# Two modulated transformer layers with attention, gated linear attention and feed-forward

A Trainium2 kernel in raw Bass, and a series of changes to it. Each change is traced through the code, then its result is given.

The kernel runs `DEPTH` = 2 layers over `T` = 640 token columns, with the residual stream in `XT`, the normalized input in `HT`, the projections in `ZT` and `V`, and shared scratch in `WORK`. The sync queue streams weights into the four slots of `RING`, and the tensor engine multiplies into the four pairs of PSUM banks called `pair(0)` to `pair(3)`. The Activation queue computes squares, roots and exponentials, and the Vector queue drains PSUM, normalizes, masks scores, carries the linear-attention states and gates the results. Each of these four queues runs its own loop over the layers, and semaphore counts offset by the layer number `l` order the queues. `Chain` counts a queue's own steps, `gemm_free` guards the reuse of PSUM pairs, and `slot_freed` with `landed` guards the weight slots.

## The inputs

The reference program's inputs, by name, type and shape:

~~~text
x_prompt: float32 [1, 128, 1024]
x_sample: float32 [1, 512, 1024]
cache_a_k: float32 [1, 2, 256, 2, 64]
cache_a_v: float32 [1, 2, 256, 2, 64]
cache_c_k: float32 [1, 2, 256, 4, 2, 32]
cache_c_v: float32 [1, 2, 256, 4, 64]
state_hgrn: float32 [1, 2, 2, 4, 64, 64]
state_gla: float32 [1, 2, 2, 4, 32, 64]
c: float32 [1, 1024]
c_ctx: float32 [1024]
w_ada: float32 [2, 1024, 6144]
b_ada: float32 [2, 6144]
norm1_g: float32 [2, 1024]
norm2_g: float32 [2, 1024]
w_in: float32 [2, 1024, 7456]
a_qn_g: float32 [2, 64]
a_kn_g: float32 [2, 64]
c_qn_g: float32 [2, 32]
c_kn_g: float32 [2, 32]
c_lambda: float32 [2, 4, 32]
c_subln_g: float32 [2, 64]
b_lb_logits: float32 [2, 2, 256]
b_norm_g: float32 [2, 64]
d_alpha_w: float32 [2, 2, 16, 128]
d_alpha_b: float32 [2, 2, 128]
d_norm_g: float32 [2, 64]
w_branch: float32 [2, 4, 256, 1024]
w_out: float32 [2, 1024, 1024]
w_up: float32 [2, 1024, 5632]
conv_w: float32 [2, 3, 5632]
conv_b: float32 [2, 5632]
w_down: float32 [2, 2816, 1024]
~~~

## The kernel

This version passes the check below. Parts that the changes do not touch are left out, as marked.

~~~python
from contextlib import ExitStack
import concourse.bass as bass
from concourse import mybir
F32 = mybir.dt.float32
U8 = mybir.dt.uint8
ALU = mybir.AluOpType
ACT = mybir.ActivationFunctionType
AX = mybir.AxisListType
P = 128
D = 1024
KT = D // P
DEPTH = 2
TS, TC = 512, 128
T = TS + TC
NT = T // P
PAST = 256
FF = 2816
FT = FF // P
EPS = 1e-6
LB_FLOOR = 1e-30
SEG = ((0, TS), (TS, T))
Z_COLS = 3360
AQ, BG, CQ, DG, AK, CK, BQ, BFF, BFB, BKF, BKB, DQ, DK, DR, DAB, NZ = 0, 2, 4, 6, 8, 9, 11, 13, 15, 17, 19, 21, 22, 23, 24, 25
DAF = DR
MIXT = 8
V_A, V_C, V_B, V_D, NV = 0, 128, 384, 640, 896
(C_BADA, C_N1, C_N2, C_CB, C_AQ, C_AK, C_CQ, C_CK, C_SUB, C_BN, C_DN, C_AB, C_W0, C_W1, C_W2, C_LB, C_COND, C_LC, C_LAM, NCOL) = (
    0, 48, 56, 64, 108, 109, 110, 111, 112, 113, 114, 115, 117, 161, 205, 249, 257, 273, 276, 404)
N_SLOT = 4
C_ADA1, C_Z, C_ADA2, C_MIX, C_OUT, C_UP, C_DOWN, CHUNKS = 0, 8, 22, 38, 70, 74, 96, 112
SLOT_W = 2048
Z_PLAN = [("q", AQ), ("kv", AK), ("fm", CQ), ("fm", CK), ("tm", V_C), ("silu", BQ), ("tm", V_B), ("ff", BFF),
          ("ff", BFB), ("silu", BG), ("dqk", DQ), ("tm", V_D), ("silu", DG), ("r", DR)]
def z_tiles():
    out = []
    for c, (kind, dst) in enumerate(Z_PLAN):
        if kind == "kv":
            out += [(c, "fm", AK, 0), (c, "tm1", V_A, 1)]
        elif kind == "tm":
            out += [(c, "tm", dst, 0), (c, "tm", dst, 1)]
        elif kind == "r":
            out += [(c, "r", dst, 0)]
        else:
            out += [(c, kind, dst + j, j) for j in range(2)]
    return out
ZT_TILES = z_tiles()
NZT = len(ZT_TILES)
USES_Z = [(NZT + 1) // 2, NZT // 2, 0, 0]
USES_MIX, USES_OUT, USES_UP, USES_DOWN = 16, 2, 11, 2
USES = [u + USES_MIX + USES_OUT + USES_UP + USES_DOWN for u in USES_Z]
N_GEMM = NZT + 64 + 8 + 44 + 8
G_MIX, G_OUT, G_UP, G_DOWN = NZT, NZT + 64, NZT + 72, NZT + 116
STEPS = 4096
QK_TILES = [(AQ, C_AQ, 64), (AQ + 1, C_AQ, 64), (AK, C_AK, 64), (CQ, C_CQ, 32), (CQ + 1, C_CQ, 32),
            (CK, C_CK, 32), (CK + 1, C_CK, 32)]
NQK = len(QK_TILES)
ATT = [(AQ + j, 64 * g, 64, AK, 0, V_A + 64 * g, 64 ** -0.5, 2 * g + j) for j in range(2) for g in range(2)] + \
      [(CQ + h // 2, 64 * (h % 2) + 32 * m, 32, CK + h // 2, 1 + h // 2, V_C + 64 * h, 32 ** -0.5, 4 + 4 * m + h)
       for m in range(2) for h in range(4)]
NU = len(ATT)
GLA = [(BQ, (BKF, BKB), (BFF, BFB), BG, V_B, 64, 1, C_BN), (BQ + 1, (BKF + 1, BKB + 1), (BFF + 1, BFB + 1), BG + 1, V_B + 128, 64, 1, C_BN),
       (DQ, (DK, DK), (DAF, DAB), DG, V_D, 32, 2, C_DN)]
LEVELS = 7
NG = NT * NU
NPASS = 2 * LEVELS + 2
NGRP = sum(g[6] for g in GLA)
NSC = NGRP * (NPASS + 1)
def keys(i):
    return 1 if i == NT - 1 else (TS + PAST) // P
def tail_step(i):
    return NU * (i + 1) + 1
def y_step(i):
    return NU * (i + 1) + 3
class Chain:
    def __init__(self, sem):
        self.sem, self.n, self.base = sem, 0, 0
    def layer(self, l):
        self.l, self.n, self.base = l, 0, l * STEPS
    def mark(self, ins):
        self.n += 1
        ins.then_inc(self.sem, 1)
    def settle(self, eng):
        eng.wait_ge(self.sem, self.base + self.n)
    def enter(self, it, per):
        self.n0, self.per, self.base = self.n, per, self.l * STEPS + it * per
    def leave(self, count):
        assert self.n - self.n0 == self.per, (self.n - self.n0, self.per)
        self.n, self.base = self.n0 + count * self.per, self.l * STEPS
    def end(self, eng):
        assert self.n <= STEPS, self.n
        if self.n < STEPS:
            eng.sem_inc(self.sem, STEPS - self.n)
def build(nc, A, O):
    ctx = ExitStack()
    with ctx:
        def sb(name, shape, dt=F32):
            return ctx.enter_context(nc.sbuf_tensor(name, shape, dt))
        def sem(name):
            return ctx.enter_context(nc.semaphore(name))
        XT = sb("XT", [P, KT, T])
        HT = sb("HT", [P, KT, T])
        RING = sb("RING", [P, N_SLOT, SLOT_W])
        ZT = sb("ZT", [P, NZ, T])
        V = sb("V", [P, NT, NV])
        WORK = sb("WORK", [P, 5120])
        KO = sb("KO", [P, T])
        KOT = sb("KOT", [P, NT, P])
        CONST = sb("CONST", [P, 4 * TS + 6 * P])
        MASK = sb("MASK", [P, NPASS, 64], U8)
        KTC = sb("KTC", [P, 3, PAST])
        VC = sb("VC", [P, 2, V_B])
        ST = sb("ST", [P, 2, 3, NT, 64])
        FIN = sb("FIN", [P, 2, 3, 64])
        COLS = sb("COLS", [P, NCOL])
        MOD = sb("MOD", [P, 48, 2])
        A1 = sb("A1", [P, KT, 2])
        A2 = sb("A2", [P, KT, 2])
        SC = sb("SC", [P, KT, 2])
        SG = sb("SG", [P, 2, KT])
        LBE = sb("LBE", [P, 2, 2, 2])
        LBM = sb("LBM", [P, 2, 2])
        LBF = sb("LBF", [P, 2, 2])
        OML = sb("OML", [P, 2, 2])
        LMS = sb("LMS", [P, 2])
        NLAM = sb("NLAM", [P, 1])
        WAL = sb("WAL", [32, 2, P])
        SUBG = sb("SUBG", [P, 1])
        EPSC = sb("EPSC", [P, 1])
        NMX = sb("NMX", [P, 2, 2])
        SUMS = sb("SUMS", [P, 2, NU])
        RCP = sb("RCP", [P, NU])
        SS = sb("SS", [P, 10])
        DEC = sb("DEC", [P, NT])
        PS = ctx.enter_context(nc.psum_tensor("PS", [P, 4, 1024], F32))
        cosA, sinA, cosC, sinC = (CONST[:, i * TS:(i + 1) * TS] for i in range(4))
        IDENT, ONES, BLK64, BLK32, ROTA, ROTC = (CONST[:, 4 * TS + i * P:4 * TS + (i + 1) * P] for i in range(6))
        LPR = WORK[:, 0:64].rearrange("p (a n) -> p a n", a=2)
        SQ = [WORK[:, 0:T], WORK[:, T:2 * T]]
        RSTD = [WORK[:, 2 * T:3 * T], WORK[:, 3 * T:4 * T]]
        TMP = [WORK[:, 4 * T:5 * T], WORK[:, 5 * T:6 * T]]
        FB = [[WORK[:, (2 * b + h) * T:(2 * b + h + 1) * T] for h in range(2)] for b in range(2)]
        PROB = [WORK[:, 0:768], WORK[:, 768:1536]]
        PROBT = [WORK[:, 1536:2304], WORK[:, 2304:3072]]
        YTOK = WORK[:, 3072:3584]
        OALL = WORK[:, 3584:4352]
        OSQ = WORK[:, 4352:4608]
        SCORE = WORK[:, 0:2560].rearrange("p (g n t) -> p g n t", g=2, n=10)
        SX = WORK[:, 2560:3200]
        QM = [WORK[:, 3200:3520], WORK[:, 3520:3840]]
        KM = [WORK[:, 3840:4480], WORK[:, 4480:5120]]
# ... lines 151 to 156 left out
        lb_shift, lb_exp, lam_sum, lam_exp, small_ready = (sem(n) for n in ("lb_shift", "lb_exp", "lam_sum", "lam_exp", "small_ready"))
        ada_done, mod_ready = sem("ada_done"), sem("mod_ready")
        sq_ready, ms_ready, rstd_ready, h_ready = sem("sq_ready"), sem("ms_ready"), sem("rstd_ready"), sem("h_ready")
        gemm_full = sem("gemm_full")
        gemm_free = [sem(f"gemm_free{i}") for i in range(4)]
        silu_sig, gla_in = sem("silu_sig"), sem("gla_in")
        qk_sq, qk_ms, qk_rstd, qk_normed, qk_rot, qk_done = (sem(f"qk_{n}") for n in ("sq", "ms", "rstd", "normed", "rot", "done"))
        al_full, al_lin, al_log, al_pow, al_ready = (sem(f"al_{n}") for n in ("full", "lin", "log", "pow", "ready"))
        s_full, nmax_ready, p_ready, pt_full, pt_a, pt_b, pv_done = (
            sem(n) for n in ("s_full", "nmax_ready", "p_ready", "pt_full", "pt_a", "pt_b", "pv_done"))
        o_taken, csq_ready, crstd, ytok_ready, yt_full, yt_kept = (
            sem(n) for n in ("o_taken", "csq_ready", "crstd", "ytok_ready", "yt_full", "yt_kept"))
        lvl_ready, sc_full, sc_kept = sem("lvl_ready"), sem("sc_full"), sem("sc_kept")
        ko_ready, ko_turned, ko_kept, ds_full, st_ready = (sem(n) for n in ("ko_ready", "ko_turned", "ko_kept", "ds_full", "st_ready"))
        go_ss, go_rstd, go_y, gy_full, gy_kept = (sem(n) for n in ("go_ss", "go_rstd", "go_y", "gy_full", "gy_kept"))
        gate_ready, mix_done, xo_done = sem("gate_ready"), sem("mix_done"), sem("xo_done")
        centre_ready, g_silu, act_done = sem("centre_ready"), sem("g_silu"), sem("act_done")
        layer_done = sem("layer_done")
        dve, act_ = Chain(sem("dve_step")), Chain(sem("act_step"))
        N_PARAM = 16 * 8
        N_STORE = 16 * 2
        def pair(i):
            return PS[:, i, :]
        def use(n):
            if n < G_MIX:
                return n % 2, n // 2
            return (n - G_MIX) % 4, USES_Z[(n - G_MIX) % 4] + (n - G_MIX) // 4
        def wait_taken(eng, l, n, turns=0):
            p, k = use(n)
            eng.wait_ge(gemm_free[p], l * USES[p] + turns + (k + 1))
        def wait_room(eng, l, n, turns=0):
            p, k = use(n)
            eng.wait_ge(gemm_free[p], l * USES[p] + turns + k)
        def wait_full(eng, l, n, tiles=0):
            eng.wait_ge(gemm_full, l * N_GEMM + tiles + (n + 1))
        def z_index(tile):
            return next(n for n, t in enumerate(ZT_TILES) if t[1] not in ("tm", "tm1") and t[2] == tile)
        Z_OF = [z_index(t) for t in range(NZ) if t not in (BKF, BKF + 1, BKB, BKB + 1, DAB)]
        block = ctx.enter_context(nc.Block())
        @block.sync
        def _(sp):
# ... lines 198 to 205 left out
            with sp.Fori(0, DEPTH) as l:
                def slot_free(i, chunks=0):
                    sp.wait_ge(slot_freed, l * CHUNKS + chunks + (i + 1))
                def part(dst, w, s, k0, k1, col, width):
                    src = w[:, bass.ds(l, 1), k0:k1, bass.ds(col, width)].rearrange("p l k n -> p (l k) n")
                    sp.dma_start(dst, src).then_inc(landed[s], 16)
                def columns(w, s, col, width):
                    dst = RING[:, s, 0:8 * width].rearrange("p (k n) -> p k n", n=width)
                    part(dst[:, 0:4, :], w, s, 0, 4, col, width)
                    part(dst[:, 4:8, :], w, s, 4, 8, col, width)
                def up_chunk(j, s, col):
                    for h in range(2):
                        dst = RING[:, s, 1024 * h:1024 * h + 1024].rearrange("p (k n) -> p k n", n=P)
                        part(dst, w_up, s, 0, 8, col + (h * FF + j * P), P)
# ... lines 220 to 223 left out
                for c in range(14):
                    slot_free(C_Z + c)
                    if c == 0:
                        dst = RING[:, C_Z % 4, :].rearrange("p (k j g d) -> p k j g d", j=2, g=2, d=64)
                        src = w_in[:, bass.ds(l, 1), :, 0:256].rearrange("p l k (g j d) -> p (l k) j g d", g=2, j=2)
                        for j in range(2):
                            for g in range(2):
                                sp.dma_start(dst[:, :, j, g], src[:, :, j, g]).then_inc(landed_q if j else landed[C_Z % 4], 16)
                        continue
                    columns(w_in, (C_Z + c) % 4, 256 * c, 256 if c < 13 else 32)
# ... lines 234 to 254 left out
                with sp.Fori(0, 2) as it:
                    for j in range(8):
                        s = (C_DOWN + j) % 4
                        slot_free(C_DOWN + j, it * 8)
                        k0 = 11 * (j % 2)
                        dst = RING[:, s, 0:11 * P].rearrange("p (k n) -> p k n", n=P)
                        part(dst[:, 0:6, :], w_dn, s, k0, k0 + 6, it * 4 * P + (j // 2) * P, P)
                        part(dst[:, 6:11, :], w_dn, s, k0 + 6, k0 + 11, it * 4 * P + (j // 2) * P, P)
            sp.wait_ge(layer_done, DEPTH)
            sp.dma_start(O["yT"], XT[:]).then_inc(y_stored, 16)
            sp.wait_ge(y_stored, 16)
        @block.gpsimd
        def _(pool):
            pool.dma_start(CONST[:], A["const"]).then_inc(consts_in, 16)
            pool.memset(ST[:], 0.0).then_inc(zero_set, 1)
            pool.memset(WORK[:], 0.0).then_inc(zero_set, 1)
            pool.wait_ge(zero_set, 2)
            pool.dma_start(WORK[:, 0:NPASS * 64], A["mask"]).then_inc(consts_in, 16)
        @block.tensor
        def _(pe):
            pe.wait_ge(consts_in, 32)
            with pe.Fori(0, DEPTH) as l:
                def chunk(i, turns=0):
                    pe.wait_ge(landed[i % N_SLOT], l * (32 * CHUNKS // N_SLOT) + turns * 32 + 32 * (i // N_SLOT + 1))
                def release(ins, first):
                    if first:
                        ins.then_inc(slot_freed, 1)
                def wide(out, lhsT, rhs, start, stop, first=False):
                    release(pe.matmul(out[:, 0:TS], lhsT, rhs[:, 0:TS], start=start, stop=stop), first)
                    return pe.matmul(out[:, TS:T], lhsT, rhs[:, TS:T], start=start, stop=stop)
                def weights(i, width):
                    return RING[:, i % N_SLOT, 0:8 * width].rearrange("p (k n) -> p k n", n=width)
                def ada(first, col, turns):
                    for s in range(4):
                        chunk(first + s, turns)
                        w = weights(first + s, 256)
                        for h in range(2):
                            for k in range(KT):
                                last = pe.matmul(pair(3)[:, bass.ds(turns * 16 + (col + 4 * s + 2 * h), 2)],
                                                 w[:, k, h * P:(h + 1) * P], SC[:, k, :], start=k == 0, stop=k == KT - 1)
                                release(last, h == 0 and k == 0)
                        last.then_inc(ada_done, 1)
                def mean_square(which):
                    for k in range(KT):
                        pe.wait_ge(sq_ready, l * 16 + (8 * which + k + 1))
                        wide(pair(2), ONES, SQ[k % 2], k == 0, k == KT - 1).then_inc(ms_ready, 1)
                with pe.Fori(0, 2) as it:
                    pe.wait_ge(cond_ready, l + 1)
                    ada(C_ADA1, 0, it)
                mean_square(0)
                pe.wait_ge(h_ready, l * 16 + 8)
                for n, (c, kind, dst, j) in enumerate(ZT_TILES):
                    chunk(C_Z + c)
                    fresh = n == 0 or ZT_TILES[n - 1][0] != c
                    if n == 1:
                        pe.wait_ge(landed_q, l * 32 + 32)
                    wait_room(pe, l, n)
                    out = pair(use(n)[0])
                    if kind == "tm":
                        w = weights(C_Z + c, 256)
# ... lines 315 to 337 left out
                for i, (t, _, hd) in enumerate(QK_TILES):
                    pe.wait_ge(qk_sq, l * NQK + (i + 1))
                    pe.wait_ge(qk_rstd, l * NQK + i)
                    wide(pair(2), BLK64 if hd == 64 else BLK32, SQ[i % 2], True, True).then_inc(qk_ms, 1)
                    pe.wait_ge(qk_normed, l * NQK + (i + 1))
                    pe.wait_ge(qk_done, l * NQK + i)
                    pe.matmul(pair(3)[:, 0:TS], ROTA if hd == 64 else ROTC, ZT[:, t, 0:TS], start=True, stop=True).then_inc(qk_rot, 1)
                wait_taken(pe, l, NZT - 1)
                wait_taken(pe, l, NZT - 2)
                for d in range(2):
                    wide(pair(d), WAL[:, d, :], ZT[0:32, DR, :], True, True).then_inc(al_full, 1)
                pe.wait_ge(al_lin, l * 2 + 2)
                pe.wait_ge(qk_done, l * NQK + NQK)
                def scores(g):
                    i, u = divmod(g, NU)
# ... lines 353 to 363 left out
                def turn(g):
                    i, u = divmod(g, NU)
                    pe.wait_ge(p_ready, l * NG + (g + 1))
                    pe.wait_ge(pt_a, l * NG + g)
                    pe.wait_ge(pt_b, l * NG + g)
                    pe.wait_ge(yt_kept, l * NT + sum(g > y_step(t) for t in range(NT)))
                    for k in range(keys(i)):
                        last = pe.transpose(pair(3)[:, k * P:(k + 1) * P], PROB[g % 2][:, k * P:(k + 1) * P], IDENT)
                    last.then_inc(pt_full, 1)
                def weigh(g):
                    i, u = divmod(g, NU)
                    v, place = ATT[u][5], ATT[u][7]
                    pe.wait_ge(pt_a, l * NG + (g + 1))
                    pe.wait_ge(pt_b, l * NG + (g + 1))
                    if u == 0 and i:
                        pe.wait_ge(o_taken, l * NT + i)
                    for k in range(keys(i)):
                        rhs = V[:, NT - 1, v:v + 64] if i == NT - 1 else V[:, k, v:v + 64] if k < 4 else VC[:, k - 4, v:v + 64]
                        last = pe.matmul(pair(0)[:, place * 64:(place + 1) * 64], PROBT[g % 2][:, k * P:(k + 1) * P], rhs,
                                         start=k == 0, stop=k == keys(i) - 1)
                    last.then_inc(pv_done, 1)
                def turn_y(i):
                    pe.wait_ge(ytok_ready, l * NT + (i + 1))
                    g = min(y_step(i) + 1, NG)
                    pe.wait_ge(pt_a, l * NG + g)
                    pe.wait_ge(pt_b, l * NG + g)
                    for k in range(4):
                        last = pe.transpose(pair(3)[:, k * P:(k + 1) * P], YTOK[:, k * P:(k + 1) * P], IDENT)
                    last.then_inc(yt_full, 1)
# ... lines 393 to 406 left out
                def group_room(cnt):
                    if cnt >= 2:
                        pe.wait_ge(sc_kept, l * NSC + (cnt - 1))
                    return pair(2 + cnt % 2)
                for x, (q, _, a, gate, vb, rows, groups, _) in enumerate(GLA):
                    for p in range(NPASS):
                        pe.wait_ge(lvl_ready, l * 45 + (15 * x + max(p, 1)))
                        for grp in range(groups):
                            out = group_room(cnt)
                            cnt += 1
                            for n in range(10):
# ... lines 418 to 425 left out
                                last = pe.matmul(out[:, hh * TS + i * 64:hh * TS + (i + 1) * 64], lhsT, rhs, start=True, stop=True)
                            last.then_inc(sc_full, 1)
                        if p in (1 + LEVELS, 1 + 2 * LEVELS):
                            d = 0 if p == 1 + LEVELS else 1
                            n6 = 2 * x + d
                            pe.wait_ge(ko_ready, l * 6 + (n6 + 1))
                            pe.wait_ge(gy_kept, l * NGRP + sum(g[6] for g in GLA[:x]))
                            for i in range(NT):
                                last = pe.transpose(pair(0)[:, i * P:(i + 1) * P], KO[:, i * P:(i + 1) * P], IDENT)
                            last.then_inc(ko_turned, 1)
                            pe.wait_ge(ko_kept, l * 6 + (n6 + 1))
                            if n6:
                                pe.wait_ge(st_ready, l * 6 + n6)
                            for i in range(NT):
                                for h in range(P // rows):
# ... lines 441 to 443 left out
                            last.then_inc(ds_full, 1)
                    pe.wait_ge(st_ready, l * 6 + (2 * x + 2))
                    pe.wait_ge(sc_kept, l * NSC + cnt)
                    for grp in range(groups):
                        out = group_room(cnt)
                        cnt += 1
                        for n in range(10):
# ... lines 451 to 454 left out
                            pe.matmul(o, SCORE[:, grp, hh * NT + i, :], V[:, i, vb + 64 * h:vb + 64 * h + 64], start=True, stop=False)
                            for d in range(2):
                                last = pe.matmul(o, ZT[r, a[d], i * P:(i + 1) * P], ST[r, d, x, i, :], start=False, stop=d == 1)
                        last.then_inc(sc_full, 1)
                    for grp in range(groups):
                        g0 = sum(g[6] for g in GLA[:x]) + grp
                        pe.wait_ge(go_y, l * NGRP + (g0 + 1))
                        if grp:
                            pe.wait_ge(gy_kept, l * NGRP + g0)
                        for i in range(NT):
                            last = pe.transpose(pair(0)[:, i * P:(i + 1) * P], KM[1][:, i * P:(i + 1) * P], IDENT)
                        last.then_inc(gy_full, 1)
                with pe.Fori(0, KT) as it:
                    pe.wait_ge(gy_kept, l * NGRP + NGRP)
                    for n in range(4):
                        chunk(C_MIX + n, it)
                        w = RING[:, (C_MIX + n) % 4, 0:1280].rearrange("p (k n) -> p k n", n=P)
                        g = G_MIX + 2 * n
                        wait_room(pe, l, g, it * 2)
                        for k in range(KT):
                            last = wide(pair(use(g)[0]), w[:, k, :], HT[:, k, :], k == 0, k == KT - 1, k == 0)
                        last.then_inc(gemm_full, 1)
                        wait_room(pe, l, g + 1, it * 2)
                        for k in range(2):
                            last = wide(pair(use(g + 1)[0]), w[:, KT + k, :], ZT[:, 2 * n + k, :], k == 0, k == 1)
                        last.then_inc(gemm_full, 1)
                pe.wait_ge(mix_done, l * KT + KT)
                for c in range(4):
                    chunk(C_OUT + c)
                    w = weights(C_OUT + c, 256)
                    for h in range(2):
                        g = G_OUT + 2 * c + h
                        wait_room(pe, l, g)
                        for k in range(KT):
                            last = wide(pair(use(g)[0]), w[:, k, h * P:(h + 1) * P], ZT[:, MIXT + k, :], k == 0, k == KT - 1, h == 0 and k == 0)
                        last.then_inc(gemm_full, 1)
                mean_square(1)
                pe.wait_ge(h_ready, l * 16 + 16)
                def up(j, turns):
                    chunk(C_UP + j, turns)
                    for h in range(2):
                        w = RING[:, (C_UP + j) % 4, 1024 * h:1024 * h + 1024].rearrange("p (k n) -> p k n", n=P)
                        g = G_UP + 2 * j + h
                        wait_room(pe, l, g, turns * 2)
                        for k in range(KT):
                            last = wide(pair(use(g)[0]), w[:, k, :], HT[:, k, :], k == 0, k == KT - 1, h == 0 and k == 0)
                        last.then_inc(gemm_full, 1)
                with pe.Fori(0, 5) as it:
                    for j in range(4):
                        up(j, it)
                for j in range(20, 22):
                    up(j, 0)
                with pe.Fori(0, 2) as it:
                    pe.wait_ge(act_done, l * FT + (FT + 2))
                    for j in range(4):
                        g = G_DOWN + j
                        wait_room(pe, l, g, it)
                        for h in range(2):
                            i = C_DOWN + 2 * j + h
                            chunk(i, it * 2)
                            w = RING[:, i % 4, 0:11 * P].rearrange("p (k n) -> p k n", n=P)
# ... lines 516 to 519 left out
        def _(act):
            step = act_
            act.wait_ge(x_in, 16)
            act.wait_ge(eps_set, 1)
            act.wait_ge(zero_set, 2)
            with act.Fori(0, DEPTH) as l:
                step.layer(l)
                at = bass.ds(l, 1)
                act.wait_ge(layer_done, l)
                act.wait_ge(states_stored, l * 16)
                act.dma_start(COLS[:], A["cols"][at].rearrange("l p n -> p (l n)")).then_inc(params_in, 16)
                act.dma_start(WAL[:], A["w_alpha"][at].rearrange("l p d n -> p (l d) n")).then_inc(params_in, 16)
                act.dma_start(KTC[:], A["keysT"][at].rearrange("l p a n -> p (l a) n")).then_inc(params_in, 16)
                act.dma_start(VC[:], A["vals"][at].rearrange("l (t p) n -> p (l t) n", p=P)).then_inc(params_in, 16)
                for d in range(2):
                    first = 0 if d == 0 else TS // P - 1
                    act.dma_start(ST[:, d, 0:2, first, :], A["hgrn"][at, :, d].rearrange("l p u v -> p (l u) v")).then_inc(params_in, 16)
                    act.dma_start(ST[:, d, 2:3, first, :], A["gla"][at, :, d:d + 1].rearrange("l p u v -> p (l u) v")).then_inc(params_in, 16)
                act.wait_ge(params_in, l * N_PARAM + N_PARAM)
                def inv_root(out, src, scale=1.0):
                    step.mark(act.activation(out, src, ACT.Ln, bias=EPSC[:, 0:1], scale=scale))
                    step.settle(act)
                    return act.activation(out, out, ACT.Exp, scale=-0.5)
                def squares(which):
                    for k in range(KT):
                        if k >= 2:
                            act.wait_ge(ms_ready, l * 16 + (8 * which + k - 1))
                        act.activation(SQ[k % 2], XT[:, k, :], ACT.Square).then_inc(sq_ready, 1)
                    act.wait_ge(ms_ready, l * 16 + (8 * which + 8))
                    inv_root(RSTD[0], pair(2)[:, 0:T]).then_inc(rstd_ready, 1)
                act.activation(SG[:].rearrange("p a b -> p (a b)"), COLS[:, C_COND:C_COND + 16], ACT.Sigmoid).then_inc(cond_sig, 1)
                act.wait_ge(lb_shift, l + 1)
                act.activation(LBE[:].rearrange("p a b c -> p (a b c)"), LBE[:].rearrange("p a b c -> p (a b c)"), ACT.Exp).then_inc(lb_exp, 1)
# ... lines 553 to 577 left out
                def qk_square(i):
                    wait_taken(act, l, z_index(QK_TILES[i][0]))
                    if i >= 2:
                        act.wait_ge(qk_ms, l * NQK + (i - 1))
                    act.activation(SQ[i % 2], ZT[:, QK_TILES[i][0], :], ACT.Square).then_inc(qk_sq, 1)
                qk_square(0)
                for i in range(NQK):
                    if i + 1 < NQK:
                        qk_square(i + 1)
                    act.wait_ge(qk_ms, l * NQK + (i + 1))
                    if i >= 2:
                        act.wait_ge(qk_normed, l * NQK + (i - 1))
                    inv_root(RSTD[i % 2], pair(2)[:, 0:T]).then_inc(qk_rstd, 1)
                act.wait_ge(qk_done, l * NQK + NQK)
                act.dma_start(O["keysT"][at].rearrange("l p a t -> p (l a) t"), ZT[:, AK:AK + 3, TS:T]).then_inc(stored, 16)
                act.dma_start(O["vals"][at].rearrange("l p n -> p (l n)"), V[:, NT - 1, 0:V_B]).then_inc(stored, 16)
                for d in range(2):
                    act.wait_ge(al_full, l * 2 + (d + 1))
                    act.activation(TMP[d], pair(d)[:, 0:T], ACT.Identity, bias=COLS[:, C_AB + d:C_AB + d + 1])
                    act.activation(SQ[d], pair(d)[:, 0:T], ACT.Abs, bias=COLS[:, C_AB + d:C_AB + d + 1]).then_inc(al_lin, 1)
                for d in range(2):
                    act.wait_ge(al_lin, l * 2 + (d + 1))
# ... lines 600 to 605 left out
                for g in range(NG + 8):
                    i, u = divmod(g, NU)
                    if g < NG:
# ... lines 609 to 619 left out
                        if g >= 2:
                            act.wait_ge(pv_done, l * NG + (g - 1))
                        act.activation(PROBT[g % 2][:, 0:min(n, TS)], pair(3)[:, 0:min(n, TS)], ACT.Copy).then_inc(pt_a, 1)
                    for i in range(NT):
                        if g == tail_step(i) + 1:
# ... lines 625 to 667 left out
        def _(v):
# ... lines 669 to 676 left out
            with v.Fori(0, DEPTH) as l:
                step.layer(l)
                def link(ins):
                    step.mark(ins)
                    step.settle(v)
                def bc(ap, n):
                    return ap.to_broadcast(list(ap.shape[:-1]) + [n])
# ... lines 684 to 692 left out
                nv.tensor_tensor(SC[:].rearrange("p k g -> p g k"), COLS[:, C_COND:C_COND + 16].rearrange("p (g k) -> p g k", g=2),
                                 SG[:], ALU.mult).then_inc(cond_ready, 1)
                v.wait_ge(lb_exp, l + 1)
                link(nv.tensor_tensor(LBM[:], LBE[:, :, 0, :], LBE[:, :, 1, :], ALU.add))
# ... lines 697 to 705 left out
                def modulation(which, a, b):
                    v.wait_ge(ada_done, l * 24 + (8, 24)[which])
                    ps = pair(3)[:, 2 * a:2 * b].rearrange("p (j g) -> p j g", g=2)
                    link(nv.tensor_tensor(MOD[:, a:b, :], ps, bc(COLS[:, C_BADA + a:C_BADA + b].rearrange("p (j o) -> p j o", o=1), 2), ALU.add))
                    scale, dst, gain = (MOD[:, 8:16, :], A1, C_N1) if which == 0 else (MOD[:, 32:40, :], A2, C_N2)
                    g = COLS[:, gain:gain + KT].rearrange("p (j o) -> p j o", o=1)
                    nv.scalar_tensor_tensor(out=dst[:], in0=scale, scalar=1.0, in1=bc(g, 2), op0=ALU.add, op1=ALU.mult).then_inc(mod_ready, 1)
                    v.wait_ge(mod_ready, l * 2 + (which + 1))
                def normed(which, gain, shift):
                    v.wait_ge(rstd_ready, l * 2 + (which + 1))
                    for k in range(KT):
                        link(nv.tensor_tensor(TMP[k % 2], XT[:, k, :], RSTD[0], ALU.mult))
                        for g, (a, b) in enumerate(SEG):
                            last = nv.tensor_scalar(HT[:, k, a:b], TMP[k % 2][:, a:b], gain[:, k, g:g + 1], MOD[:, shift + k, g:g + 1],
                                                    ALU.mult, ALU.add)
                            if g == 0:
                                step.mark(last)
                        last.then_inc(h_ready, 1)
                modulation(0, 0, 16)
                normed(0, A1, 0)
# ... lines 726 to 738 left out
                for i, (t, col, hd) in enumerate(QK_TILES):
                    cos, sin = (cosA, sinA) if hd == 64 else (cosC, sinC)
                    v.wait_ge(qk_rstd, l * NQK + (i + 1))
                    nv.scalar_tensor_tensor(out=ZT[:, t, :], in0=ZT[:, t, :], scalar=COLS[:, col:col + 1], in1=RSTD[i % 2],
                                            op0=ALU.mult, op1=ALU.mult).then_inc(qk_normed, 1)
                    v.wait_ge(qk_normed, l * NQK + (i + 1))
                    step.mark(nv.tensor_tensor(TMP[0][:, 0:TS], ZT[:, t, 0:TS], cos, ALU.mult))
                    v.wait_ge(qk_rot, l * NQK + (i + 1))
                    link(nv.tensor_tensor(TMP[1][:, 0:TS], pair(3)[:, 0:TS], sin, ALU.mult))
                    nv.tensor_tensor(ZT[:, t, 0:TS], TMP[0][:, 0:TS], TMP[1][:, 0:TS], ALU.add).then_inc(qk_done, 1)
                for d in range(2):
                    v.wait_ge(al_log, l * 2 + (d + 1))
                    nv.scalar_tensor_tensor(out=TMP[d], in0=TMP[d], scalar=0.0, in1=SQ[d], op0=ALU.min, op1=ALU.subtract).then_inc(al_pow, 1)
                def maxima(g):
                    i, u = divmod(g, NU)
                    n = keys(i) * P
                    v.wait_ge(s_full, l * NG + (g + 1))
                    link(nv.tensor_reduce(NMX[:, g % 2, 0:1], pair(1 + g % 2)[:, 0:n], AX.X, ALU.max, negate=True))
                    nv.tensor_scalar(NMX[:, g % 2, 1:2], NMX[:, g % 2, 0:1], ATT[u][6], None, ALU.mult).then_inc(nmax_ready, 1)
                v.wait_ge(al_ready, l * 2 + 2)
                maxima(0)
                for g in range(NG + 8):
# ... lines 761 to 763 left out
                    if g < NG:
# ... lines 765 to 768 left out
                        if n > TS:
                            nv.tensor_copy(PROBT[g % 2][:, TS:n], pair(3)[:, TS:n]).then_inc(pt_b, 1)
                        else:
                            v.sem_inc(pt_b, 1)
# ... lines 773 to 792 left out
                                             OALL[:, 0:256].rearrange("p (u n) -> p u n", n=64), bc(ss, 64), ALU.mult).then_inc(ytok_ready, 1)
                        if g == y_step(i):
                            v.wait_ge(yt_full, l * NT + (i + 1))
                            y = pair(3)[:, 0:512].rearrange("p (a b t) -> p a b t", a=2, b=2)
                            step.mark(nv.tensor_copy(ZT[:, AQ:AQ + 2, i * P:(i + 1) * P], y[:, 0, :, :]))
                            nv.tensor_scalar(ZT[:, CQ:CQ + 2, i * P:(i + 1) * P], y[:, 1, :, :], SUBG[:, 0:1], None, ALU.mult).then_inc(yt_kept, 1)
                v.wait_ge(yt_kept, l * NT + NT)
                v.wait_ge(gla_in, l * 4 + 4)
                cnt = 0
                def keep(grp, p):
                    nonlocal cnt
                    v.wait_ge(sc_full, l * NSC + (cnt + 1))
                    v.wait_ge(mask_set, 1)
                    for hh in range(2):
                        ps, tile = pair(2 + cnt % 2)[:, hh * TS:hh * TS + 320], SCORE[:, grp, hh * NT:(hh + 1) * NT, :]
                        if p < 2:
                            out, m = tile[:, :, p::2], MASK[:, 2 * LEVELS + p, :]
                            data = ps.rearrange("p (n t) -> p n t", n=NT)
                            m = m.rearrange("p (o t) -> p o t", o=1).to_broadcast([P, NT, 64])
                        else:
                            d, m0 = divmod(p - 2, LEVELS)
                            h = 1 << m0
                            out = tile.rearrange("p n (b w h) -> p n b w h", w=2, h=h)[:, :, :, 1 - d, :]
                            data = ps.rearrange("p (n b h) -> p n b h", n=NT, h=h)
                            m = MASK[:, p - 2, :].rearrange("p (o b h) -> p o b h", o=1, h=h).to_broadcast([P, NT, 64 // h, h])
                        ins = nv.copy_predicated(out, m, data)
                        if hh == 0:
                            step.mark(ins)
                    ins.then_inc(sc_kept, 1)
                    cnt += 1
                def states(x, d):
                    v.wait_ge(ds_full, l * 6 + (2 * x + d + 1))
                    ds = pair(1)[:, 0:320].rearrange("p (i n) -> p i n", n=64)
                    for i in (range(0, 3) if d == 0 else range(3, 0, -1)):
                        nxt = i + 1 if d == 0 else i - 1
                        link(nv.scalar_tensor_tensor(out=ST[:, d, x, nxt, :], in0=ST[:, d, x, i, :], scalar=DEC[:, i:i + 1], in1=ds[:, i, :],
                                                     op0=ALU.mult, op1=ALU.add))
                    nv.tensor_copy(FIN[:, d, x, :], ds[:, NT - 1, :]).then_inc(st_ready, 1)
                for x, (q, ks, a, gate, vb, rows, groups, gain) in enumerate(GLA):
                    before = sum(g[6] for g in GLA[:x])
# ... lines 833 to 836 left out
                    else:
                        ins = nv.tensor_tensor(KO[:], ZT[:, ks[0], :], ZT[:, ks[1], :], ALU.add)
                    ins.then_inc(lvl_ready, 1)
                    for d in range(2):
                        R = ZT[:, a[d], :]
                        link(nv.memset(SX, 1.0))
                        for m in range(LEVELS):
                            p, h = 2 + LEVELS * d + m, 1 << m
                            near, far = (1, 0) if d == 0 else (0, 1)
                            def half(ap, w):
                                return ap.rearrange("p (b w h) -> p b w h", w=2, h=h)[:, :, w, :]
                            def edge(ap, w):
                                e = half(ap, w)
                                return e[:, :, h - 1:h] if d == 0 else e[:, :, 0:1]
                            k_out, q_out = KM[p % 2], QM[p % 2]
                            if p >= 4:
                                v.wait_ge(sc_full, l * NSC + (before * (NPASS + 1) + groups * (p - 1)))
                            step.mark(nv.tensor_tensor(half(k_out, far), half(ZT[:, ks[d], :], far), half(SX, far), ALU.mult))
                            nv.tensor_tensor(q_out.rearrange("p (b h) -> p b h", h=h), half(ZT[:, q, :], near), half(R, near), ALU.mult).then_inc(lvl_ready, 1)
                            link(nv.tensor_tensor(half(SX, far), half(SX, far), bc(edge(R, near), h), ALU.mult))
                            link(nv.tensor_tensor(half(R, near), half(R, near), bc(edge(R, far), h), ALU.mult))
# ... lines 858 to 872 left out
                    for grp in range(groups):
                        g0 = before + grp
                        v.wait_ge(sc_full, l * NSC + (cnt + 1))
                        o = pair(2 + cnt % 2).rearrange("p (hh c) -> p hh c", hh=2)[:, :, 0:320].rearrange("p hh (i v) -> p hh i v", v=64)
                        nv.tensor_copy(KM[0].rearrange("p (i hh v) -> p hh i v", hh=2, v=64), o).then_inc(sc_kept, 1)
                        cnt += 1
                        v.wait_ge(sc_kept, l * NSC + cnt)
                        link(nv.tensor_tensor(KM[1], KM[0], KM[0], ALU.mult))
                        nv.tensor_reduce(SS[:], KM[1].rearrange("p (n v) -> p n v", v=64), AX.X, ALU.add).then_inc(go_ss, 1)
                        v.wait_ge(go_rstd, l * NGRP + (g0 + 1))
                        nv.tensor_tensor(KM[1].rearrange("p (n v) -> p n v", v=64), KM[0].rearrange("p (n v) -> p n v", v=64),
                                         bc(SS[:].rearrange("p (n o) -> p n o", o=1), 64), ALU.mult).then_inc(go_y, 1)
                        v.wait_ge(gy_full, l * NGRP + (g0 + 1))
                        nv.scalar_tensor_tensor(out=ZT[:, gate + grp, :], in0=pair(0)[:, 0:T], scalar=COLS[:, gain:gain + 1],
                                                in1=ZT[:, gate + grp, :], op0=ALU.mult, op1=ALU.mult).then_inc(gy_kept, 1)
                with v.Fori(0, KT) as it:
                    v.wait_ge(stored, l * N_STORE + N_STORE)
                    step.enter(it, 3)
                    for n in range(4):
# ... lines 892 to 905 left out
                def residual(g, k, shift, turns, flag):
                    p = use(g)[0]
                    for s, (a, b) in enumerate(SEG):
                        x = XT[:, bass.ds(k, 1), a:b].rearrange("p a t -> p (a t)")
                        gate = MOD[:, bass.ds(k + shift, 1), s:s + 1].rearrange("p a t -> p (a t)")
                        ins = nv.scalar_tensor_tensor(out=x, in0=pair(p)[:, a:b], scalar=gate, in1=x, op0=ALU.mult, op1=ALU.add)
                        if s == 0:
                            step.mark(ins)
                    ins.then_inc(gemm_free[p], 1)
# ... lines 915 to 958 left out
def shape_constants():
    import numpy as np
    def rope(hd):
        half = hd // 2
        freqs = np.float32(10000.0) ** (-np.arange(0, half, 2, dtype=np.float32) / np.float32(half))
        row = np.repeat(np.arange(TS // 64), 64).astype(np.float32)
        col = np.tile(np.arange(64), TS // 64).astype(np.float32)
        r, c = row[:, None] * freqs, col[:, None] * freqs
        ang = np.concatenate([r, r, c, c], axis=-1)
        return [np.tile(f(ang).T, (P // hd, 1)).astype(np.float32) for f in (np.cos, np.sin)]
    def rotation(hd):
        q = hd // 4
        m = np.zeros((P, P), np.float32)
        for d in range(P):
            if d // q % 2 == 0:
                m[d + q, d] = -1.0
            else:
                m[d - q, d] = 1.0
        return m
# ... lines 978 to 992 left out
def kernel(**inputs):
# ... lines 994 to 998 left out
    def columns(x):
        return x.reshape(x.shape[0], -1, P).transpose(0, 2, 1)
    def twice(x):
        return np.tile(x, (1, P // x.shape[1]))[:, :, None]
    def each(x):
        return np.broadcast_to(x, (DEPTH,) + x.shape)
# ... lines 1005 to 1034 left out
    A = {k: nc.dram_tensor(f"in_{k}", x.shape, mybir.dt.from_np(x.dtype), kind="ExternalInput").ap() for k, x in arrays.items()}
    O = {k: nc.dram_tensor(f"out_{k}", s, F32, kind="ExternalOutput").ap() for k, s in outs.items()}
# ... lines 1037 to 1048 left out
~~~

## The check

Each version is built for the chip and then run in the instruction-level simulator with its race detector on. The run must end, and the outputs must be finite and agree with the reference within bounds. A version can fail by a data race (a PSUM bank conflict among them), a semaphore race, a deadlock, NaN or inf, wrong values, a read of memory that it has not written, or a refusal by the build. The simulator fills memory that was never written with NaN and refuses most reads of bytes that still belong to an earlier tile.

## Change 1, to the kernel above

~~~diff
--- before.py
+++ after.py
@@ -166,7 +166,7 @@
             sem(n) for n in ("s_full", "nmax_ready", "p_ready", "pt_full", "pt_a", "pt_b", "pv_done"))
         o_taken, csq_ready, crstd, ytok_ready, yt_full, yt_kept = (
             sem(n) for n in ("o_taken", "csq_ready", "crstd", "ytok_ready", "yt_full", "yt_kept"))
-        lvl_ready, sc_full, sc_kept = sem("lvl_ready"), sem("sc_full"), sem("sc_kept")
+        lvl_ready, sc_full, sc_kept, scores_seen = sem("lvl_ready"), sem("sc_full"), sem("sc_kept"), sem("scores_seen")
         ko_ready, ko_turned, ko_kept, ds_full, st_ready = (sem(n) for n in ("ko_ready", "ko_turned", "ko_kept", "ds_full", "st_ready"))
         go_ss, go_rstd, go_y, gy_full, gy_kept = (sem(n) for n in ("go_ss", "go_rstd", "go_y", "gy_full", "gy_kept"))
         gate_ready, mix_done, xo_done = sem("gate_ready"), sem("mix_done"), sem("xo_done")
@@ -464,8 +464,8 @@
                         for i in range(NT):
                             last = pe.transpose(pair(0)[:, i * P:(i + 1) * P], KM[1][:, i * P:(i + 1) * P], IDENT)
                         last.then_inc(gy_full, 1)
+                pe.wait_ge(gy_kept, l * NGRP + NGRP)
                 with pe.Fori(0, KT) as it:
-                    pe.wait_ge(gy_kept, l * NGRP + NGRP)
                     for n in range(4):
                         chunk(C_MIX + n, it)
                         w = RING[:, (C_MIX + n) % 4, 0:1280].rearrange("p (k n) -> p k n", n=P)
@@ -500,6 +500,7 @@
                             last = wide(pair(use(g)[0]), w[:, k, :], HT[:, k, :], k == 0, k == KT - 1, h == 0 and k == 0)
                         last.then_inc(gemm_full, 1)
                 with pe.Fori(0, 5) as it:
+                    pe.wait_ge(h_ready, l * 16 + 16)
                     for j in range(4):
                         up(j, it)
                 for j in range(20, 22):
@@ -802,7 +803,7 @@
                 def keep(grp, p):
                     nonlocal cnt
                     v.wait_ge(sc_full, l * NSC + (cnt + 1))
-                    v.wait_ge(mask_set, 1)
+                    v.sem_inc(scores_seen, 1)
                     for hh in range(2):
                         ps, tile = pair(2 + cnt % 2)[:, hh * TS:hh * TS + 320], SCORE[:, grp, hh * NT:(hh + 1) * NT, :]
                         if p < 2:
~~~

The change moves the `gy_kept` wait ahead of the mixing loop, adds an `h_ready` wait inside the five-turn loop around `up`, and replaces the `mask_set` wait in `keep` by an increment of a new semaphore, `scores_seen`. Two things are to be checked: whether `MASK` is completely written before `copy_predicated` reads it in `keep`, and whether one `gy_kept` wait covers the gated `ZT` reads of all `KT` turns.

`pool.dma_start(WORK[:, 0:NPASS * 64], A["mask"])` puts the mask into columns 0 to 1023 of `WORK`, since `NPASS` is 16. `SQ[0]` is columns 0 to 639 and `SQ[1]` columns 640 to 1279, so, since the kernel above passes, the copy from `WORK` into `MASK`, which stands in a part left out, must have ended before layer 0's Squares overwrite those columns. Those Squares raise `sq_ready`, `mean_square(0)` waits for it, `inv_root` follows `ms_ready` and raises `rstd_ready`, and `normed(0, A1, 0)` waits for that on the Vector queue. `keep` comes later on that queue, so `MASK` is full without the removed wait.

`GLA` has 1 + 1 + 2 groups, so `NGRP` is 4, and the write of each gated tile raises `gy_kept` once. The wait for `l * NGRP + NGRP` precedes all eight turns on the tensor queue. They read `ZT` tiles 0 to 7: tiles 2, 3, 6 and 7 are gated, and the Vector queue passed `v.wait_ge(yt_kept, l * NT + NT)` for the other four before gating. The added `h_ready` wait asks for a count already met after `mean_square(1)`.

Verdict: it passes the check.

Result: the version passed the check.

## Change 2, on top of change 1

~~~diff
--- before.py
+++ after.py
@@ -464,8 +464,8 @@
                         for i in range(NT):
                             last = pe.transpose(pair(0)[:, i * P:(i + 1) * P], KM[1][:, i * P:(i + 1) * P], IDENT)
                         last.then_inc(gy_full, 1)
-                pe.wait_ge(gy_kept, l * NGRP + NGRP)
                 with pe.Fori(0, KT) as it:
+                    pe.wait_ge(gy_kept, l * NGRP + NGRP)
                     for n in range(4):
                         chunk(C_MIX + n, it)
                         w = RING[:, (C_MIX + n) % 4, 0:1280].rearrange("p (k n) -> p k n", n=P)
@@ -489,7 +489,6 @@
                             last = wide(pair(use(g)[0]), w[:, k, h * P:(h + 1) * P], ZT[:, MIXT + k, :], k == 0, k == KT - 1, h == 0 and k == 0)
                         last.then_inc(gemm_full, 1)
                 mean_square(1)
-                pe.wait_ge(h_ready, l * 16 + 16)
                 def up(j, turns):
                     chunk(C_UP + j, turns)
                     for h in range(2):
~~~

The change moves the `gy_kept` wait back inside the mixing loop and removes the `h_ready` wait after `mean_square(1)`, leaving the one inside the five-turn loop. Two things are to be checked: whether every read of `HT` in `up` follows the `h_ready` count for the second normalization, and whether `pair(2)` is read by `inv_root` before an `up` matmul overwrites it.

`normed` raises `h_ready` once per `k`, eight times a call, behind the two `HT` writes of that `k` in the Vector engine's FIFO. The tensor queue asks `l * 16 + 8` for the first call, so `l * 16 + 16` counts the second. Between `mean_square(1)` and the loop stands only `def up`, which issues nothing. Each of the five turns opens with `pe.wait_ge(h_ready, l * 16 + 16)` and then makes four calls of `up`; `up(20, 0)` and `up(21, 0)` follow on the same queue. All 22 calls read `HT` behind the full count.

`up` numbers its products `G_UP + 2 * j + h`, and `use` gives pair (72 + 2j + h) % 4. So `j` = 0 fills pairs 0 and 1, and `j` = 1 is the first to write `pair(2)`. `inv_root` reads `pair(2)` in its Ln, settles, and raises `rstd_ready` on its Exp. `normed` waits for `rstd_ready` before writing `HT`, so the `h_ready` count includes that read. The `gy_kept` wait asks the same number, `l * 4 + 4`, in all eight turns.

Verdict: it passes the check.

Result: the version passed the check.

## Change 3, to the kernel above

~~~diff
--- before.py
+++ after.py
@@ -489,7 +489,6 @@
                             last = wide(pair(use(g)[0]), w[:, k, h * P:(h + 1) * P], ZT[:, MIXT + k, :], k == 0, k == KT - 1, h == 0 and k == 0)
                         last.then_inc(gemm_full, 1)
                 mean_square(1)
-                pe.wait_ge(h_ready, l * 16 + 16)
                 def up(j, turns):
                     chunk(C_UP + j, turns)
                     for h in range(2):
~~~

The change removes the tensor queue's `h_ready` wait between `mean_square(1)` and the `up` matmuls. Two things are to be checked: whether every matmul in `up` reads `HT` only after the second normalization has written it, and whether `pair(2)` keeps the mean square until `inv_root` has read it.

After `mean_square(1)` the tensor queue goes straight to `up(0, it)`. Two waits stand there: `chunk` for the weights in slot 74 % 4 = 2, and `wait_room` on `gemm_free[0]`, because `use(G_UP)` gives pair 72 % 4 = 0. That second count only shows that earlier products in pair 0 were drained. The first matmul then reads columns 0 to 511 of `HT[:, 0, :]`.

The second normalization starts from the last `ms_ready` of `mean_square(1)`: Activation runs the Ln and the Exp, raises `rstd_ready`, and only then does `normed` write `HT[:, k, a:b]` on the Vector queue. Its `h_ready` increments were the signal back to the tensor queue, and neither remaining wait carries them. The read of `HT` by `up` and the write by `normed` are unordered, so the product can use the first normalization's values while Vector overwrites them: a data race on `HT`.

`pair(2)` is exposed too, since `up(1, it)` writes it and `gemm_free[2]` does not count the read in `inv_root`. That write comes 32 matmuls after the first read of `HT`, so the `HT` read is the earlier of the two unordered accesses on the tensor queue.

Verdict: it fails with a data race.

Result: the version failed with a data race.

~~~text
RaceCondition: Single-core race (core 0)
WRITE(HT) without proper synchronization with prior op READ(HT) which is PE instruction #3308, but this WRITE is only synchronized with PE instructions through #3307.
Prior Instruction I-4688 :  PE Matmult wait:S[gemm_free0]>=R[PE_tmp_4685] out=[dt.float32@PS_set:[[4096, 128], [1, 512]]] in=[dt.float32@HT_set:[[5120, 128], [1, 512]], dt.float32@RING_set+4096:[[8192, 128], [1, 128]]] start_tensor_calc=True stop_tensor_calc=False tile_size=(128, 128) tile_position=(0, 0)  update:S[slot_freed]++1
[cut]
~~~
